# A change to a kernel

A Trainium2 kernel in raw Bass. Each change is traced through the code before it is run; then its result is given, and at the end why.

## The inputs

From the reference program:

~~~python
D_MODEL = 1024
BATCH = 1
SEQ = 512
DEPTH = 1
CHUNK = 64
Q_BLOCK = 128
PLE_DIM = 256
D_MIX = D_MODEL
D_ATTN = D_MIX // 2
D_CONV = D_MIX - D_ATTN
N_HEADS_A = 4
HEAD_DIM_V = D_ATTN // N_HEADS_A
HEAD_DIM_QK = HEAD_DIM_V // 2
CONV_WIDTH = 3
N_IN_PARTS = 8
D_IN = 4 * D_ATTN + 4 * D_CONV
EPS = 1e-6
SUBLN_EPS = 1e-5
DEPTH_2 = 2
N_A_LAYERS = DEPTH_2 // 2
N_B_LAYERS = DEPTH_2 - N_A_LAYERS
CHUNK_2 = 128
A_WIDTH = 2 * D_MODEL
A_GROUPS = 8
A_GROUP_CH = A_WIDTH // A_GROUPS
HEAD_DIM = 64
N_Q_HEADS = D_MODEL // HEAD_DIM
N_KV_HEADS = 4
Q_PER_KV = N_Q_HEADS // N_KV_HEADS
B_WIDTH = N_Q_HEADS * HEAD_DIM
KV_WIDTH = N_KV_HEADS * HEAD_DIM
WINDOW = 128
BLOCK = 128
_drawn_inputs = setup_inputs
def setup_inputs(seed=0):
    out = dict(first_inputs(seed))
    for name, value in second_inputs(seed + 1).items():
        if name != "x":
            out[name + "_2"] = value
    return out
def setup_inputs(seed=0):
    import zlib
    import numpy as np
    out = dict(_drawn_inputs(seed))
    spreads = {}
    factors = {'lambda_k1': 2.773,
     'lambda_q2': 2.922,
     'subln_gain': 13.305,
     'post_norm_gain': 8.912,
     'ple_norm_gain': 17.183,
     'a_ln_g_2': 17.826,
     'a_ln_b_2': 42.163,
     'a_b_s_2': 4.994,
     'a_pre_g_2': 2.682,
     'a_post_g_2': 4.545,
     'kv_norm_g_2': 3.906,
     'b_sinks_2': 30.096,
     'b_pre_g_2': 4.098,
     'b_post_g_2': 17.644}
    for name, (base, spread) in spreads.items():
        noise = np.random.default_rng([zlib.crc32(name.encode()), seed]).standard_normal(out[name].shape)
        drawn = base * np.exp(spread * noise) if base else spread * noise
        out[name] = __import__('jax').numpy.asarray(drawn.astype(out[name].dtype))
    for name, factor in factors.items():
        out[name] = (out[name] * factor).astype(out[name].dtype)
    return out
~~~

## The kernel

This version passes the check below. Parts that the changes do not touch are left out, as marked.

~~~python
import math
from contextlib import ExitStack
from itertools import count
import concourse.bass as bass
from concourse import mybir
P = 128
S = 512
T = S // P
D = 1024
KD = D // P
HALF = 512
NH1, DV1, DQK1 = 4, 128, 64
LAM_INIT = 0.8 - 0.6 * math.exp(0.0)
AW = 2048
KA = AW // P
NG = 8
NQ, NKV, DH = 16, 4, 64
PLE = 256
# ... lines 19 to 22 left out
UNIT = 2048
RAW = UNIT // 2
def weight_units():
# ... lines 26 to 32 left out
        for stage, n in (("c", 5), ("u", 6), ("b", 4), ("zc", 7)):
            u += [(stage, j, "F", "w_in", 0, part(n) + 256 * j)]
# ... lines 35 to 41 stand in the diff
        u += [(f"a{half}", 2 * c + kh, "T", "a_w_out_2", 8 * half + 4 * kh, 512 * c)
              for c in range(2) for kh in range(2)]
# ... lines 44 to 48 left out
UNITS = weight_units()
SLOTTED = [n for n, u in enumerate(UNITS) if u[0] != "v5"]
# ... lines 51 to 56 stand in the diff
    for _s in ("c", "u", "b", "zc"):
        JOBS1 += [(_s, 2 * _j), (_s, 2 * _j + 1)]
# ... lines 59 to 69 left out
HEADS = {("v", 0, 0, t): 2 for t in range(T)} | {("wo", 0, 0, t): 3 for t in range(T)}
HEADS |= {("gate", 1, 1, 3): 2, ("a1", 1, 1, 2): 2, ("a1", 1, 1, 3): 2}
def tensor_order():
# ... lines 73 to 95 left out
    o += [("T", "gate", 0, 0, 0)] + [("tr", "x1", 3, j) for j in range(2)]
    o += [("T", "gate", 0, 0, t) for t in range(1, T)] + [("wt", j) for j in range(2)]
    o += [("T", "gate", 0, 1, t) for t in range(2)] + [("rw", j) for j in range(2)]
# ... lines 99 to 108 stand in the diff
            o += [("s4", 2 * j + f) for f in range(2)]
        o += [("T", f"a{half}", c, kh, t) for c in range(2 - half) for kh in range(2) for t in range(T)]
# ... lines 111 to 129 left out
BLOCK = {b: n + 1 for n, b in enumerate(ORDER)}
def bank_of(b):
    kind = b[0]
    if kind == "tr":
        name, t, j = b[1:]
        return {"x": (2 * t + j) % 4, "p": 4 + j, "x1": t + 4 * j, "h": (2 * t + j) % 4,
                "n": (2 * t + j) % 4}[name]
    if kind in ("F", "Fa", "Fk"):
        s, f = b[1:]
        if s in ("z4", "u4"):
            return 4 * (f // 2 % 2) + f % 2 + 2 * (s == "u4")
        if s == "k5":
            return 6 + f
        if s in ("q5", "z5"):
            return ([("q5", 0), ("q5", 1)] + JOBS2).index((s, f)) % 3
        return [x[1:] for x in ORDER if x[0] == "F"].index((s, f)) % 4
    if kind in ("T", "Th"):
# ... lines 147 to 153 stand in the diff
            "ple": lambda t, c: t + 4 * c, "wt": lambda j: 4 + j, "rw": lambda j: 6 + j,
            "v5": lambda t: 4 + t % 2, "s5": lambda s, m: 4 + m, "t5": lambda s, kt: 6 + kt,
            "o5": lambda s: 3}[kind](*b[1:])
def opens(b):
    if b[0] == "T":
        return b[3] == 0 and b[1:] not in HEADS
    if b[0] == "Th":
# ... lines 161 to 166 stand in the diff
def previous_in_bank():
    last, before = {}, {}
    for b in ORDER:
        bank = bank_of(b)
# ... lines 171 to 175 left out
def program(nc, x, p, pre_norm_gain, w_in, lambda_q1, lambda_k1, lambda_q2, lambda_k2, subln_gain,
# ... lines 177 to 181 left out
    MATRICES = {"w_in": w_in[0], "w_out": w_out[0], "w_ple_proj": w_ple_proj[0],
# ... lines 183 to 185 left out
    with ctx:
        sb = lambda name, shape, dt=f32: ctx.enter_context(nc.sbuf_tensor(name, shape, dt))
        sem = lambda name: ctx.enter_context(nc.semaphore(name))
        raw = sb("raw", [P, 4, RAW])
        whi = sb("whi", [P, 2, UNIT], f32r)
        wlo = sb("wlo", [P, 2, UNIT], f32r)
        with nc.sbuf_tensor("zg", [P, KD, S], f32) as zg:
            pass
        actA_lo = sb("actA_lo", [P, KD, S], f32r)
        with nc.sbuf_tensor("o5", [P, KD, S], f32) as o5:
            pass
        actA_hi = sb("actA_hi", [P, KD, S], f32r)
        actB_hi, actB_lo = sb("actB_hi", [P, KD, S], f32r), sb("actB_lo", [P, KD, S], f32r)
        resid = sb("resid", [P, T, D])
        with nc.sbuf_tensor("parts", [P, 4, AW], f32r) as parts:
            pass
        big = sb("big", [P, 4, AW])
        with nc.sbuf_tensor("rests", [P, 6, HALF], f32r) as rests:
            pass
        gain = sb("gain", [P, 3, D])
# ... lines 206 to 208 left out
        with nc.sbuf_tensor("pT1", [P, HALF], f32r) as pT1:
# ... lines 210 to 225 left out
        vsum, nmu = sb("vsum", [P, T, 4]), sb("nmu", [P, 2, T])
# ... lines 227 to 231 left out
        with ExitStack() as place:
            place.enter_context(nc.sbuf_tensor("kept", [P, 2 * D + HALF], f32))
# ... lines 234 to 236 left out
        psum = [ctx.enter_context(nc.psum_tensor(f"bank{b}", [P, HALF], f32)) for b in range(8)]
# ... lines 238 to 260 left out
        def halves_of(n, c):
            w = slice(c * HALF, (c + 1) * HALF)
# ... lines 263 to 278 stand in the diff
        pe_block = sem("pe_block")
        BY_HALF = ("m1", "x2", "a", "f")
        NORMS = {n: k for k, n in enumerate(("x", "m1", "e", "x2", "ln", "a", "h3", "f"))}
# ... lines 282 to 285 left out
        hi = {n: sem(f"hi_{n}") for n in ("x", "p", "x1", "h", "n", "conv", "attn", "y4", "y5")}
        lo = {n: sem(f"lo_{n}") for n in hi}
# ... lines 288 to 301 left out
        post_scaled, x1_ready, e_copied, e_normed = (sem("post_scaled"), sem("x1_ready"),
# ... lines 303 to 308 stand in the diff
        part_copied, part_added, a_gained, h3_ready = (sem("part_copied"), sem("part_added"),
# ... lines 310 to 323 left out
        def emptied(b):
# ... lines 325 to 328 left out
            if kind == "F":
# ... lines 330 to 336 left out
                return {"za": za_gated, "c": c_copied, "u": g_made,
                        "b": b_mult, "zc": zc_gated, "z4": z4_gated, "u4": u4_gelu,
                        "z5": z5_gated}[s], f + 1
# ... lines 340 to 348 stand in the diff
            return {"sc": (scored, 2 * a + b[-1] + 1), "tw": (wt_copied, a + 1),
                    "pv": (attn_copied, a // 4 + 1), "ta": (attn_out, a + 1),
                    "ple": (squared["e"], 2 * a + b[-1] + 1), "wt": (wct_copied, a + 1),
                    "rw": (rw_copied, a + 1), "s4": (s4_scaled, a + 1), "v5": (v5_lo, a + 1),
                    "s5": (s5_scored, 4 * a + 2 * b[-1] + 2), "o5": (o5_copied, 2 * a + 2)}[kind]
        def last_block(n):
            s, j, kind = UNITS[n][:3]
            if kind == "P":
                return BLOCK["ple", T - 1, 1]
            if s == "v5":
# ... lines 359 to 377 stand in the diff
            x_load(0)
            sp.dma_start(gain[:, 0], spread(pre_norm_gain[0:1, :], D)).then_inc(gain_in[0], 16)
# ... lines 380 to 386 left out
            for n, v in enumerate((lambda_q1, lambda_k1, lambda_q2, lambda_k2)):
                sp.dma_start(lamv[:, n], spread(v[0:1, :], DQK1)).then_inc(small_in, 16)
# ... lines 389 to 399 left out
            def gain_loads():
                sp.wait_ge(pe_block, BLOCK["sc", 15, 1])
                sp.dma_start(gain[:, 1], spread(post_norm_gain[0:1, :], D)).then_inc(gain_in[1], 16)
                sp.dma_start(gain[:, 2], spread(ple_norm_gain[0:1, :], D)).then_inc(gain_in[2], 16)
                sp.dma_start(gain[:, 0], spread(a_pre_g_2[0:1, :], D)).then_inc(gain_in[0], 16)
            def ws_load():
                sp.wait_ge(conv_out, 4)
                sp.dma_start(wsr.rearrange("t (g s) -> t g s", g=NG),
                             a_w_s_2[0].rearrange("g t s -> t g s")).then_inc(ws_in, 16)
            def bs_load():
                sp.wait_ge(pe_block, BLOCK["tr", "p", 0, 1])
# ... lines 411 to 427 stand in the diff
                    sp.wait_ge(out_ready, 2 * t + c + 1)
                    sp.dma_start(out[0, t * P:(t + 1) * P, half], resid[:, t, half]).then_inc(stored, 16)
            sp.wait_ge(stored, 2 * 16 * T)
        @block.gpsimd
        def _(pool):
# ... lines 433 to 440 left out
            def root(name, t, width):
                n = NORMS[name]
                nth = next(roots)
                pool.wait_ge(squared[name], T + t + 1 if name in BY_HALF else t + 1 if name == "ln" else 2 * (t + 1))
                m = ms[:, n, t:t + 1]
                if name == "ln":
                    pool.tensor_scalar(m, ss[:, n, t, 0:1], 1.0 / width, EPS, ALU.mult, ALU.add)\
                        .then_inc(ms_ready, 1)
                else:
                    pool.tensor_scalar(m, ss[:, n, t, 0:1], ss[:, n, t, 1:2], EPS, ALU.add,
                                       ALU.add).then_inc(ms_ready, 1)
                pool.wait_ge(ms_ready, nth)
                pool.tensor_tensor(rstd[:, n, t:t + 1], m, mhalf[:, 0:1], ALU.pow).then_inc(rstd_ready[name], 1)
# ... lines 454 to 460 left out
            scaled = [0]
# ... lines 462 to 469 stand in the diff
                if s in ("q5", "z5") and not by_dve:
# ... lines 471 to 477 left out
                if u in SLOT_BEFORE:
                    pool.wait_ge(pe_block, last_block(SLOT_BEFORE[u]))
# ... lines 480 to 483 left out
                for i in range(2):
                    H, _ = halves_of(u, 2 * (n % 2) + i)
                    pool.tensor_scalar(H, src[:, i * HALF:(i + 1) * HALF], 1.0, 1.0,
                                       ALU.mult, ALU.mult).then_inc(w_hi, 1)
                for f in after.get(n - 0.5, ()):
# ... lines 489 to 495 stand in the diff
                pool.wait_ge(ws_in, 16)
# ... lines 497 to 512 left out
            after = {}
            at = lambda s, j, h: 2 * UNIT_NO[s, j] + h
# ... lines 515 to 517 left out
            after[1] = [lambda: root("x", 3, D)]
            after[at("ple", 0, 0)] = [lambda: root("m1", 0, D)]
# ... lines 520 to 527 stand in the diff
            after[at("v5", 0, 1) - 0.5] = [lambda: root("h3", 0, D), lambda: root("a", 1, D)]
            after[at("v5", 0, 1)] = [lambda: root("h3", 1, D)]
# ... lines 530 to 535 stand in the diff
            for t in range(T):
                root("f", t, D)
        @block.scalar
        def _(act):
            A = nc.scalar.activation
# ... lines 541 to 548 left out
            def turned(name, t, j):
                b = ("tr", name, t, j)
                act.wait_ge(pe_block, BLOCK[b])
                bank = psum[bank_of(b)][:, :]
# ... lines 553 to 558 stand in the diff
                act.wait_ge(x_in[t], 16)
                for c in range(2):
# ... lines 561 to 575 left out
            for f in range(4):
                act.wait_ge(pe_block, BLOCK["F", "q", f])
                for m in range(2):
                    rows = slice(m * DQK1, (m + 1) * DQK1)
# ... lines 580 to 667 left out
            def gate_out(c, t):
# ... lines 669 to 674 left out
                A(th[:, :], psum[t + 4 * c][:, :], ACT.Tanh, scale=0.5).then_inc(gate_tanh, 1)
# ... lines 676 to 681 left out
                    square_x2(t - 1, 0)
            square_x2(3, 0)
# ... lines 684 to 689 stand in the diff
            gate_out(1, 2)
            square_x2(1)
            turned_h(0)
            gate_out(1, 3)
# ... lines 694 to 713 stand in the diff
                act.wait_ge(pe_block, BLOCK["F", "z4", f])
                act.wait_ge(z4_gated, f) if f else act.wait_ge(gate_mult, 8)
                A(th[:, :], psum[bank_of(("F", "z4", f))][:, :], ACT.Tanh, scale=0.5).then_inc(z4_tanh, 1)
            def u4_out(f):
                act.wait_ge(pe_block, BLOCK["F", "u4", f])
# ... lines 719 to 831 left out
        def _(dve):
# ... lines 833 to 1023 left out
            def gate_in(c, t):
# ... lines 1025 to 1027 left out
                dve.wait_ge(e_normed, t + 1)
# ... lines 1029 to 1033 left out
                V.scalar_tensor_tensor(resid[:, t, half], acc[:, 0, :], 0.5, resid[:, t, half], ALU.mult,
                                       ALU.add).then_inc(x2_ready, 1)
            for t in range(T):
                gate_in(0, t)
# ... lines 1038 to 1043 stand in the diff
            normed("h", "x2", 0, 0, "h")
            gate_in(1, 2)
            normed("h", "x2", 1, 0, "h")
            rest_h(0)
# ... lines 1048 to 1060 stand in the diff
            def z4_in(f):
                dve.wait_ge(z4_tanh, f + 1)
                if f >= 2:
                    dve.wait_ge(lo["y4"], f - 1)
                V.scalar_tensor_tensor(acc[:, f % 2, :], th[:, :], 1.0, psum[bank_of(("F", "z4", f))][:, :],
                                       ALU.add, ALU.mult).then_inc(z4_gated, 1)
            def u4_in(f):
                dve.wait_ge(u4_gelu, f + 1)
                dve.wait_ge(z4_gated, f + 1)
                V.tensor_tensor(acc[:, f % 2, :], acc[:, f % 2, :], gcv[:, f % 2, 0:S], ALU.mult).then_inc(zu_made, 1)
# ... lines 1071 to 1122 left out
            def h3_in(t):
                dve.wait_ge(rstd_ready["a"], t + 1)
                dve.wait_ge(a_gained, 4 + t + 1)
                for c in range(2):
                    half = slice(c * HALF, (c + 1) * HALF)
                    V.scalar_tensor_tensor(resid[:, t, half], gained(c)(t), rstd[:, NORMS["a"], t:t + 1],
                                           resid[:, t, half], ALU.mult, ALU.add).then_inc(h3_ready, 1)
# ... lines 1130 to 1132 left out
            def v5_rest(t):
                dve.wait_ge(v5_hi, t + 1)
                V.tensor_tensor(v5(t, 1), psum[bank_of(("v5", t))][:, 0:256], v5(t, 0).bitcast(f32), ALU.subtract)\
                    .then_inc(v5_lo, 1)
# ... lines 1137 to 1145 stand in the diff
            for t in range(T):
                part_in(0, t)
# ... lines 1148 to 1261 left out
                V.tensor_tensor(part_(t, c), psum[bank_of(("T", "f", c, 1, t))][:, :],
                                gain[:, 1, c * HALF:(c + 1) * HALF], ALU.mult)\
# ... lines 1264 to 1266 left out
            for t in range(T):
# ... lines 1268 to 1270 left out
                for c in range(2):
                    half = slice(c * HALF, (c + 1) * HALF)
                    V.scalar_tensor_tensor(resid[:, t, half], part_(t, c), rstd[:, NORMS["f"], t:t + 1],
                                           resid[:, t, half], ALU.mult, ALU.add).then_inc(out_ready, 1)
        @block.tensor
        def _(pe):
            M = nc.tensor.matmul
            def exact(out_, whi_, wlo_, xhi_, xlo_, start, stop):
                M(out_, whi_, xhi_, start=start, stop=False)
                M(out_, whi_, xlo_, start=False, stop=False)
                return M(out_, wlo_, xhi_, start=False, stop=stop)
            def weights_of(stage, j, first_half=False):
                n = UNIT_NO[stage, j]
                pe.wait_ge(w_lo, 2 * n + (1 if first_half else 2))
                return whi[:, SLOT[n], :], wlo[:, SLOT[n], :]
            def feature_major(kind, stage, f):
                H, L = weights_of(stage, f // 2)
                aH, aL = READS[stage]
                tokens = slice(0, S)
                if stage == "k5":
                    tokens = slice(0, S // 2) if kind == "Fa" else slice(S // 2, S)
                aH, aL = aH[:, :, tokens], aL[:, :, tokens]
                out_ = psum[bank_of(("F", stage, f))][:, tokens]
                first, last = (0, KD // 2) if kind == "Fk" else (KD // 2 * ((stage, f) in JOBS2), KD)
                for k in range(first, last):
                    c = slice(k * 256 + (f % 2) * P, k * 256 + (f % 2) * P + P)
                    ins = exact(out_, H[:, c], L[:, c], aH[:, k, :], aL[:, k, :], k == 0, k == KD - 1)
                return ins
            def token_major(stage, c, kh, t, head=False):
                first = HEADS.get((stage, c, kh, t), 0)
                H, L = weights_of(stage, 2 * c + kh, head and first <= 2)
                aH, aL = READS[stage]
                bank = bank_of(("T", stage, c, kh, t))
                rows = slice(t * P, (t + 1) * P)
                for k in range(first) if head else range(first, 4):
                    w = slice(k * HALF, (k + 1) * HALF)
                    a = 4 * kh + k
# ... lines 1308 to 1313 stand in the diff
                    if name == "p":
                        src = ptok[:, k * PLE + j * P:k * PLE + (j + 1) * P]
                    elif name == "x1":
                        src = resid[:, t, (4 * j + k) * P:(4 * j + k + 1) * P]
                    else:
                        src = tok[:, t % 2, (4 * j + k) * P:(4 * j + k + 1) * P]
                    ins = nc.tensor.transpose(bank[:, k * P:(k + 1) * P], src, ident[:, :])
                return ins
            def ready(b):
# ... lines 1323 to 1333 left out
                if kind in ("F", "Fa"):
                    if s == "q":
                        pe.wait_ge(lo["x"], 2 * T)
                    if s == "k5":
                        pe.wait_ge(lo["n"], T if kind == "Fa" else 2 * T)
                if kind in ("T", "Th"):
                    c, kh, t = b[2:]
                    if s == "v":
# ... lines 1342 to 1353 stand in the diff
                    pe.wait_ge(lo["n"], 2 * (s + 1))
# ... lines 1355 to 1383 left out
            def work(b):
                kind = b[0]
                bank = psum[bank_of(b)]
                if kind == "tr":
                    return turn(*b[1:])
                if kind in ("F", "Fa", "Fk"):
# ... lines 1390 to 1395 stand in the diff
                    n = (qt + 1) * P
# ... lines 1397 to 1399 left out
                if kind == "tw":
                    for k in range(STEPS1[b[1]][1] + 1):
                        c = slice(k * P, (k + 1) * P)
                        ins = nc.tensor.transpose(bank[:, c], wgt1[:, c], ident[:, :])
                    return ins
                if kind == "pv":
                    h, qt = STEPS1[b[1]]
                    for k in range(qt + 1):
                        ins = M(bank[:, qt * P:(qt + 1) * P], wgtT1[:, k * P:(k + 1) * P],
                                tile(vtok, k)[:, h * P:(h + 1) * P], start=k == 0, stop=k == qt)
                    return ins
                if kind == "ta":
                    for k in range(T):
                        c = slice(k * P, (k + 1) * P)
                        ins = nc.tensor.transpose(bank[:, c], tile(qT, b[1])[:, c], ident[:, :])
                    return ins
                if kind == "ple":
                    t, c = b[1:]
                    H, L = weights_of("ple", 0)
                    rows = slice(t * P, (t + 1) * P)
                    for k in range(2):
                        w = slice(k * D + c * HALF, k * D + (c + 1) * HALF)
                        ins = exact(bank[:, :], actA_hi[:, k, rows], actA_lo[:, k, rows], H[:, w], L[:, w],
                                    k == 0, k == 1)
                    return ins
                if kind == "wt":
                    for k in range(4):
                        g = 4 * b[1] + k
                        ins = nc.tensor.transpose(bank[:, k * P:(k + 1) * P], wsr[:, g * P:(g + 1) * P], ident[:, :])
# ... lines 1429 to 1431 left out
                if kind == "s4":
                    f = b[1]
                    for n in range(T):
                        ins = M(bank[:, n * P:(n + 1) * P], big[:, n, f * P:(f + 1) * P],
                                wcT[:, (f // 2) * P:(f // 2 + 1) * P], start=True, stop=True)
                    return ins
                if kind == "v5":
                    t = b[1]
                    n = UNIT_NO["v5", 0]
                    pe.wait_ge(w_lo, 2 * n + 2)
                    rows = slice(t * P, (t + 1) * P)
                    for k in range(KD):
                        H, L = halves_of(n, k // 2)
                        w = slice((k % 2) * 256, (k % 2 + 1) * 256)
                        ins = exact(bank[:, 0:256], actB_hi[:, k, rows], actB_lo[:, k, rows], H[:, w], L[:, w],
                                    k == 0, k == KD - 1)
                    return ins
                if kind == "s5":
# ... lines 1450 to 1453 left out
                    for j in range(2):
# ... lines 1455 to 1457 left out
                        ins = M(out_, q, klo(g)[:, keys], start=False, stop=True)
                    return ins
                if kind == "t5":
                    i, kt = b[1:]
                    for h in range(4):
                        ins = nc.tensor.transpose(bank[:, h * P:(h + 1) * P],
# ... lines 1464 to 1497 left out
~~~

## The check

Each version is built for the chip and then run in the instruction-level simulator with its race detector on. The run must end, and the outputs must be finite and agree with the reference within bounds. A version can fail by a data race, a semaphore race, a deadlock, NaN or inf, wrong values, a read of memory that it has not written, or a refusal by the build. The simulator fills memory that was never written with NaN and refuses most reads of bytes that still belong to an earlier tile.

## Change 1, to the kernel above

~~~diff
--- before.py
+++ after.py
@@ -35,7 +35,7 @@
     u += [("wo", 2 * c + kh, "T", "w_out", 4 * kh, 512 * c) for c in range(2) for kh in range(2)]
     u += [("ple", 0, "P", "w_ple_proj", 0, 0)]
     u += [("gate", 2 * c + kh, "T", "w_ple_gate", 4 * kh, 512 * c) for c in range(2) for kh in range(2)]
-    u += [("v4", 2 * c + kh, "T", "a_w_in_2", 4 * kh, AW + 512 * c) for c in range(4) for kh in range(2)]
+    u += [("v4", q, "S", "a_w_in_2", 0, AW + 1024 * (q // 7)) for q in range(14)]
     for half in range(2):
         for j in range(4 * half, 4 * half + 4):
             u += [("z4", j, "F", "a_w_in_2", 0, 2 * AW + 256 * j), ("u4", j, "F", "a_w_in_2", 0, 256 * j)]
@@ -51,6 +51,28 @@
 SLOT = {n: k % 2 for k, n in enumerate(SLOTTED)}
 SLOT_BEFORE = {n: SLOTTED[k - 2] for k, n in enumerate(SLOTTED) if k >= 2}
 UNIT_NO = {(s, j): n for n, (s, j, *_) in enumerate(UNITS)}
+WHOLE = {n: k for k, n in enumerate(n for n, u in enumerate(UNITS) if u[2] != "S")}
+BANK7 = (4, 6, 0, 2, 4, 6, 2)
+ROOMS = {("v4", 0): "BAG", ("v4", 1): "GAB"}
+ROOM = {"A": (0, 1), "B": (2, 3), "G": (4, 5)}
+LOADS7 = (("11", 0), ("21", 1), ("12", 2), ("22", 2), ("12", 0), ("22", 1), ("22", 0), ("21", 0))
+ADDED7 = {3: (6, 7), 4: (8, 9), 6: (8, 9), 7: (8, 9)}
+OPERAND7 = (0, 1, 4, 3, 6, 5, 7)
+def landings():
+    seen, at = [0] * 10, {}
+    for n, (s, j, kind, *_) in enumerate(UNITS):
+        if kind != "S":
+            for h in range(2):
+                seen[(2 * WHOLE[n] + h) % 4] += 16
+                at[n, h] = seen[(2 * WHOLE[n] + h) % 4]
+        elif j % 7 == 0:
+            for k, (_, r) in enumerate(LOADS7):
+                for h in range(2):
+                    room = ADDED7.get(k, ROOM[ROOMS[s, j // 7][r]])[h]
+                    seen[room] += 16
+                    at[s, j // 7, k, h] = seen[room]
+    return at
+LANDED = landings()
 STEPS1 = [(h, qt) for h in range(NH1) for qt in range(T)]
 JOBS1 = [("za", f) for f in range(4)]
 for _j in range(2):
@@ -99,10 +121,9 @@
     o += [("T", "gate", 0, 1, t) for t in range(2, T)]
     turn = lambda name, t: [("tr", name, t, j) for j in range(2)]
     o += [("T", "gate", 1, 0, t) for t in range(T)] + [("T", "gate", 1, 1, t) for t in range(3)]
-    o += [("Th", "gate", 1, 1, 3)] + turn("h", 0) + [("T", "gate", 1, 1, 3)] + turn("h", 1) + [("T", "v4", 0, 0, 0)]
-    o += turn("h", 2) + [("T", "v4", 0, 0, 1)] + turn("h", 3) + [("T", "v4", 0, 0, t) for t in (2, 3)]
-    o += [("T", "v4", 0, 1, t) for t in range(T)]
-    o += [("T", "v4", c, kh, t) for c in range(1, 4) for kh in range(2) for t in range(T)]
+    o += [("Th", "gate", 1, 1, 3)] + turn("h", 0) + [("T", "gate", 1, 1, 3), ("S", "v4", 0, 0)] + turn("h", 1)
+    o += [("S", "v4", 0, 1)] + turn("h", 2) + [("S", "v4", 1, 0)] + turn("h", 3) + [("S", "v4", 1, 1)]
+    o += [("S", "v4", q, r) for q in range(2, 14) for r in range(2)]
     for half in range(2):
         for j in range(4 * half, 4 * half + 4):
             o += [("F", s, 2 * j + f) for s in ("z4", "u4") for f in range(2)]
@@ -147,7 +168,10 @@
         s, c, _, t = b[1:]
         if s == "f":
             return BANKS_F[c][t]
-        return t + 4 * (1 if s == "v" else (c + (s == "v4")) % 2)
+        return t + 4 * (1 if s == "v" else c % 2)
+    if kind == "S":
+        s, q, r = b[1:]
+        return r + BANK7[q % 7]
     if kind == "s4":
         return 4 * (b[1] // 2 % 2) + b[1] % 2
     return {"sc": lambda i, m: 4 + m, "tw": lambda i: 6, "pv": lambda i: 7, "ta": lambda h: 4,
@@ -161,6 +185,8 @@
         return b[3] == 0
     if b[0] == "F":
         return b[1] != "k5" and b[1:] not in JOBS2
+    if b[0] == "S":
+        return True
     if b[0] == "pv":
         return STEPS1[b[1]][1] == 0
     return True
@@ -263,16 +289,31 @@
             if UNITS[n][0] == "v5":
                 return v5hi[:, w], v5lo[:, w]
             return whi[:, SLOT[n], w], wlo[:, SLOT[n], w]
+        room7 = lambda s, g, r, h: (lambda n: raw[:, n, :] if n < 4 else gain[:, n - 3, :])(ROOM[ROOMS[s, g][r]][h])
+        out_v4 = lambda t, c: big[:, t, c * HALF:(c + 1) * HALF]
+        hT = lambda j: big[:, :, D + j * HALF:D + (j + 1) * HALF]
+        s7 = lambda act, i: act[:, 2 * i:2 * i + 2, :].rearrange("p a (b c) -> p (a b) c", b=2)
+        def quarter7(s, g, nth, h):
+            _, _, _, name, _, c0 = UNITS[UNIT_NO[s, 7 * g]]
+            quarter, r = LOADS7[nth]
+            k = 4 * (quarter[0] == "2") + 2 * h
+            c = c0 + HALF * (quarter[1] == "2")
+            src = MATRICES[name][k * P:(k + 2) * P, c:c + HALF].rearrange("(k p) c -> p k c", p=P)
+            return room7(s, g, r, h).rearrange("p (k c) -> p k c", k=2), src, raw_in[ADDED7.get(nth, ROOM[ROOMS[s, g][r]])[h]]
+        def of_product(s, q, h):
+            n = UNIT_NO[s, q]
+            w = slice(h * RAW, (h + 1) * RAW)
+            return room7(s, q // 7, LOADS7[OPERAND7[q % 7]][1], h), whi[:, SLOT[n], w], wlo[:, SLOT[n], w]
         ACTS = {"x": (actA_hi, actA_lo), "p": (actA_hi, actA_lo), "x1": (actA_hi, actA_lo),
                 "h": (actB_hi, actB_lo), "n": (actB_hi, actB_lo)}
         READS = {**dict.fromkeys(("q", "k", "v", "za", "b", "c", "u", "zc"), (actA_hi, actA_lo)),
                  "wo": (actB_hi, actB_lo), "gate": (actA_hi, actA_lo),
-                 **dict.fromkeys(("v4", "z4", "u4"), (actB_hi, actB_lo)),
+                 **dict.fromkeys(("z4", "u4"), (actB_hi, actB_lo)),
                  "a0": (actA_hi, actA_lo), "a1": (actA_hi, actA_lo),
                  **dict.fromkeys(("v5", "k5", "q5", "z5"), (actB_hi, actB_lo)),
                  "f": (actA_hi, actA_lo)}
         x_in = [sem(f"x_in{t}") for t in range(T)]
-        raw_in = [sem(f"raw_in{n}") for n in range(4)]
+        raw_in = [sem(f"raw_in{n}") for n in range(6)] + [sem(f"{n}_added{h}") for n in ("t3", "t") for h in range(2)]
         small_in, gain_in = sem("small_in"), [sem(f"gain_in{g}") for g in range(3)]
         p_in, ws_in, bs_in, stored = sem("p_in"), sem("ws_in"), sem("bs_in"), sem("stored")
         dve_scaled, w_scaled, w_hi, w_lo = sem("dve_scaled"), sem("w_scaled"), sem("w_hi"), sem("w_lo")
@@ -303,6 +344,8 @@
                                                      sem("e_copied"), sem("e_normed"))
         wct_copied, rw_copied = sem("wct_copied"), sem("rw_copied")
         gate_tanh, gate_mult, x2_ready = sem("gate_tanh"), sem("gate_mult"), sem("x2_ready")
+        w7_hi, w7_lo, x7_kept, c7_made = sem("w7_hi"), sem("w7_lo"), sem("x7_kept"), sem("c7_made")
+        s7_made, s7_hi, s7_lo = sem("s7_made"), sem("s7_hi"), sem("s7_lo")
         v_gelu, mu_step, v_normed = sem("v_gelu"), sem("mu_step"), sem("v_normed")
         z4_tanh, z4_gated, u4_gelu, zu_made = sem("z4_tanh"), sem("z4_gated"), sem("u4_gelu"), sem("zu_made")
         s4_bias, s4_scaled, y4_made = sem("s4_bias"), sem("s4_scaled"), sem("y4_made")
@@ -340,9 +383,15 @@
             if kind == "T":
                 s, c, _, t = b[1:]
                 return {"v": (v_copied, t + 1), "wo": (post_scaled, 2 * t + c + 1),
-                        "gate": (gate_tanh, 4 * c + t + 1), "v4": (v_gelu, 4 * c + t + 1),
+                        "gate": (gate_tanh, 4 * c + t + 1),
                         "a0": (part_copied, 4 * c + t + 1), "a1": (part_added, 4 * c + t + 1),
                         "f": (f_gained, 4 * c + t + 1)}[s]
+            if kind == "S":
+                _, q, r = b[1:]
+                g = q // 7
+                if q % 7 == 0:
+                    return x7_kept, 2 * g + r + 1
+                return c7_made, 14 * g + r + {1: 1, 2: 9, 3: 7, 4: 3, 5: 11, 6: 13}[q % 7]
             a = b[1]
             if kind == "t5":
                 return (pt_lo[1], a + 1) if b[2] else (pt_lo[0], kt0_steps(a))
@@ -359,19 +408,56 @@
                 return BLOCK["v5", T - 1]
             if kind == "F":
                 return BLOCK["F", s, 2 * j + 1]
+            if kind == "S":
+                return BLOCK["S", s, j, 1]
             return max(BLOCK["T", s, j // 2, j % 2, t] for t in range(T))
         block = ctx.enter_context(nc.Block())
         @block.sync
         def _(sp):
             def load_half(n):
                 s, j, kind, name, k0, c0 = UNITS[n // 2]
-                if n >= 4:
-                    sp.wait_ge(w_lo, n - 3)
+                r = 2 * WHOLE[n // 2] + n % 2
+                if s == "z4" and j == 0:
+                    sp.wait_ge(w7_lo, 2 * 10 + n % 2 + 1)
+                elif s == "u4" and j == 0:
+                    sp.wait_ge(w7_lo, 2 * 12 + n % 2 + 1)
+                elif r >= 4:
+                    sp.wait_ge(w_lo, r - 3)
                 tiles, cols = {"F": (4, 256), "T": (2, 512), "P": (1, 1024)}[kind]
                 k = k0 + tiles * (n % 2)
                 src = MATRICES[name][k * P:(k + tiles) * P, c0:c0 + cols].rearrange("(k p) c -> p k c", p=P)
-                dst = raw[:, n % 4, :].rearrange("p (k c) -> p k c", k=tiles)
-                sp.dma_start(dst, src).then_inc(raw_in[n % 4], 16)
+                dst = raw[:, r % 4, :].rearrange("p (k c) -> p k c", k=tiles)
+                sp.dma_start(dst, src).then_inc(raw_in[r % 4], 16)
+            def load7(s, g, nth, h):
+                dst, src, landed = quarter7(s, g, nth, h)
+                sp.dma_start(dst, src).then_inc(landed, 16)
+            def loads_v4():
+                before = 2 * WHOLE[UNIT_NO["gate", 3]]
+                for h in range(2):
+                    sp.wait_ge(w_lo, before - 1 + h)
+                    load7("v4", 0, 0, h)
+                sp.wait_ge(x1_ready, T)
+                sp.wait_ge(e_normed, T)
+                for h in range(2):
+                    load7("v4", 0, 2, h)
+                for h in range(2):
+                    sp.wait_ge(w_lo, before + 1 + h)
+                    load7("v4", 0, 1, h)
+                for h in range(2):
+                    sp.wait_ge(w7_lo, 2 * 1 + h + 1)
+                    load7("v4", 0, 5, h)
+                for h in range(2):
+                    sp.wait_ge(w7_lo, 2 * 3 + h + 1)
+                    load7("v4", 1, 0, h)
+                for h in range(2):
+                    sp.wait_ge(w7_lo, 2 * 5 + h + 1)
+                    load7("v4", 1, 1, h)
+                for h in range(2):
+                    sp.wait_ge(w7_lo, 2 * 6 + h + 1)
+                    load7("v4", 1, 2, h)
+                for h in range(2):
+                    sp.wait_ge(w7_lo, 2 * 8 + h + 1)
+                    load7("v4", 1, 5, h)
             spread = lambda row, n: row.to_broadcast([P, n])
             def x_load(t):
                 sp.dma_start(resid[:, t], x[0, t * P:(t + 1) * P, :]).then_inc(x_in[t], 16)
@@ -411,17 +497,19 @@
                 sp.dma_start(bsB[:, :], spread(a_b_s_2[0:1].rearrange("a g t -> a (g t)"), NG * P))\
                   .then_inc(bs_in, 16)
             def apost_load():
-                sp.wait_ge(e_normed, T)
+                sp.wait_ge(w7_lo, 2 * 13 + 2)
                 sp.dma_start(gain[:, 2], spread(a_post_g_2[0:1, :], D)).then_inc(gain_in[2], 16)
             def bpost_load():
-                sp.wait_ge(x1_ready, T)
+                sp.wait_ge(w7_lo, 2 * 13 + 1)
                 sp.dma_start(gain[:, 1], spread(b_post_g_2[0:1, :], D)).then_inc(gain_in[1], 16)
             late = {UNIT_NO["wo", 0]: gain_loads, UNIT_NO["za", 0]: p_load, UNIT_NO["wo", 3]: ws_load,
-                    UNIT_NO["ple", 0]: bs_load, UNIT_NO["v4", 2]: apost_load, UNIT_NO["v4", 4]: bpost_load}
+                    UNIT_NO["ple", 0]: bs_load, UNIT_NO["z4", 1]: apost_load, UNIT_NO["z4", 2]: bpost_load,
+                    UNIT_NO["v4", 0]: loads_v4}
             for n in range(4, 2 * len(UNITS)):
                 if n % 2 == 0 and n // 2 in late:
                     late[n // 2]()
-                load_half(n)
+                if n // 2 in WHOLE:
+                    load_half(n)
             for t in range(T):
                 for c in range(2):
                     half = slice(c * HALF, (c + 1) * HALF)
@@ -462,8 +550,9 @@
             def split_half(n):
                 u = n // 2
                 s, kind = UNITS[u][0], UNITS[u][2]
-                src = raw[:, n % 4, :]
-                pool.wait_ge(raw_in[n % 4], 16 * (n // 4 + 1))
+                nth = 2 * WHOLE[u] + n % 2
+                src = raw[:, nth % 4, :]
+                pool.wait_ge(raw_in[nth % 4], LANDED[u, n % 2])
                 by_dve = 0 <= n - 2 * UNIT_NO["v5", 0] < 8
                 if by_dve:
                     pool.wait_ge(dve_scaled, 4 * (n - 2 * UNIT_NO["v5", 0] + 1))
@@ -489,7 +578,7 @@
                     f()
                 for i in range(2):
                     H, L = halves_of(u, 2 * (n % 2) + i)
-                    pool.wait_ge(w_hi, 2 * n + i + 1)
+                    pool.wait_ge(w_hi, 2 * nth + i + 1)
                     ins = pool.tensor_tensor(L, src[:, i * HALF:(i + 1) * HALF], H.bitcast(f32), ALU.subtract)
                 ins.then_inc(w_lo, 1)
             def mask_ws():
@@ -520,8 +609,18 @@
             after[at("ple", 0, 1)] = [lambda t=t: root("m1", t, D) for t in range(1, T)]
             after[at("gate", 1, 0)] = [lambda t=t: root("e", t, D) for t in range(T)]
             after[at("gate", 0, 1)] = [mask_ws]
-            after[at("v4", 0, 1) - 0.5] = [lambda: root("x2", 0, D)]
-            after[at("v4", 0, 1)] = [lambda t=t: root("x2", t, D) for t in range(1, T)]
+            def add_load(g, nth):
+                q = {4: 0, 6: 2, 7: 4}.get(nth)
+                for h in range(2):
+                    dst, src, landed = quarter7("v4", g, nth, h)
+                    if q is None:
+                        pool.wait_ge(quarter7("v4", g, 2, h)[2], LANDED["v4", g, 2, h])
+                    else:
+                        pool.wait_ge(w7_lo, 14 * g + 2 * q + h + 1)
+                    pool.dma_start(dst, src, accum_op=ALU.add).then_inc(landed, 16)
+            after[at("gate", 3, 1)] = [lambda: add_load(0, 3), lambda: add_load(0, 4)]
+            after[at("gate", 3, 1)] += [lambda t=t: root("x2", t, D) for t in range(T)]
+            after[at("gate", 3, 1)] += [lambda g=g, n=n: add_load(g, n) for g in range(2) for n in (3, 4, 6, 7)[2 - 2 * g:]]
             after[at("u4", 0, 1)] = [lambda t=t: root("ln", t, AW) for t in range(T)]
             after[at("q5", 1, 0)] = [make_dist]
             after[at("v5", 0, 0)] = [lambda: root("a", 0, D)]
@@ -530,6 +629,8 @@
             after[at("k5", 0, 0)] = [lambda: root("a", 2, D)]
             after[at("k5", 0, 1)] = [lambda: root("h3", 2, D), lambda: root("a", 3, D), lambda: root("h3", 3, D)]
             for n in range(2 * len(UNITS)):
+                if n // 2 not in WHOLE:
+                    continue
                 split_half(n)
                 for f in after.get(n, ()):
                     f()
@@ -553,6 +654,8 @@
                 if name == "p":
                     A(actA_hi[:, j, :], bank, ACT.Copy).then_inc(hi[name], 1)
                 else:
+                    if name == "h":
+                        A(hT(j)[:, :, t * P:(t + 1) * P], bank.rearrange("p (k c) -> p k c", k=4), ACT.Copy)
                     A(ACTS[name][0][:, 4 * j:4 * j + 4, t * P:(t + 1) * P],
                       bank.rearrange("p (k c) -> p k c", k=4), ACT.Copy).then_inc(hi[name], 1)
             def square_x(t):
@@ -684,6 +787,24 @@
             def turned_h(t):
                 for j in range(2):
                     turned("h", t, j)
+            def hi_v4(q):
+                g, m = divmod(q, 7)
+                act.wait_ge(pe_block, last_block(SLOT_BEFORE[UNIT_NO["v4", q]]))
+                for h in range(2):
+                    src, H, _ = of_product("v4", q, h)
+                    act.wait_ge(quarter7("v4", g, OPERAND7[m], h)[2], LANDED["v4", g, OPERAND7[m], h])
+                    A(H, src, ACT.Copy).then_inc(w7_hi, 1)
+            def sum_hi(i):
+                act.wait_ge(s7_made, i + 1)
+                A(s7(actA_hi, i), hT(1 - (i == 1))[:, :, S // 2:S], ACT.Copy).then_inc(s7_hi, 1)
+            def keep_v4(q, r):
+                act.wait_ge(pe_block, BLOCK["S", "v4", q, r])
+                A(out_v4(2 + r, 2 * (q // 7)), psum[bank_of(("S", "v4", q, r))][:, :], ACT.Copy).then_inc(x7_kept, 1)
+            def gelu_v4(g, t, c, nth):
+                act.wait_ge(c7_made, 14 * g + nth)
+                A(out_v4(t, 2 * g + c), out_v4(t, 2 * g + c), ACT.Gelu_apprx_tanh,
+                  accum_out=vsum[:, t, 2 * g + c:2 * g + c + 1]).then_inc(v_gelu, 1)
+            hi_v4(0)
             gate_out(1, 0)
             gate_out(1, 1)
             square_x2(0)
@@ -694,20 +815,42 @@
             square_x2(2)
             turned_h(1)
             square_x2(3)
+            hi_v4(1)
             turned_h(2)
+            keep_v4(0, 0)
+            keep_v4(0, 1)
             turned_h(3)
+            for q in range(1, 14):
+                g, m = divmod(q, 7)
+                if q < 13:
+                    hi_v4(q + 1)
+                if 1 <= q <= 4:
+                    sum_hi(q - 1)
+                if m == 0:
+                    for r in range(2):
+                        keep_v4(q, r)
+                    for r in range(2):
+                        gelu_v4(0, 2 + r, 1, 9 + r)
+                if q == 8:
+                    for r in range(2):
+                        gelu_v4(0, r, 1, 11 + r)
+                    for r in range(2):
+                        gelu_v4(0, 2 + r, 0, 13 + r)
+                if m == 3:
+                    for r in range(2):
+                        gelu_v4(g, r, 0, 1 + r)
+            for r in range(2):
+                gelu_v4(1, 2 + r, 1, 9 + r)
+            for r in range(2):
+                gelu_v4(1, r, 1, 11 + r)
+            for r in range(2):
+                gelu_v4(1, 2 + r, 0, 13 + r)
             def ln_square(t):
                 act.wait_ge(mu_step, 2 * (t + 1))
                 if t:
                     act.wait_ge(squared["ln"], t)
                 A(tok[:, :, :].rearrange("p a b -> p (a b)"), big[:, t, :], ACT.Square,
                   bias=nmu[:, 1, t:t + 1], accum_out=ss[:, NORMS["ln"], t, 0:1]).then_inc(squared["ln"], 1)
-            for c in range(4):
-                for t in range(T):
-                    b = ("T", "v4", c, 1, t)
-                    act.wait_ge(pe_block, BLOCK[b])
-                    A(big[:, t, c * HALF:(c + 1) * HALF], psum[bank_of(b)][:, :], ACT.Gelu_apprx_tanh,
-                      accum_out=vsum[:, t, c:c + 1]).then_inc(v_gelu, 1)
             for t in range(T):
                 ln_square(t)
             def z4_out(f):
@@ -1038,6 +1181,37 @@
             def rest_h(t):
                 for j in range(2):
                     rest("h", t, j)
+            def lo_v4(q):
+                for h in range(2):
+                    src, H, L = of_product("v4", q, h)
+                    dve.wait_ge(w7_hi, 2 * q + h + 1)
+                    V.tensor_tensor(L, src, H.bitcast(f32), ALU.subtract).then_inc(w7_lo, 1)
+            def act_sum(i):
+                upper, lower = slice(0, S // 2), slice(S // 2, S)
+                a11, a12, a21, a22 = hT(0)[:, :, upper], hT(1)[:, :, upper], hT(0)[:, :, lower], hT(1)[:, :, lower]
+                if i == 0:
+                    dve.wait_ge(hi["h"], 2 * T)
+                else:
+                    dve.wait_ge(s7_lo, i)
+                place, first, second, op = ((a22, a21, a22, ALU.subtract), (a21, a11, a21, ALU.subtract),
+                                            (a22, a22, a11, ALU.subtract), (a22, a12, a22, ALU.add))[i]
+                V.tensor_tensor(place, first, second, op).then_inc(s7_made, 1)
+            def act_sum_lo(i):
+                dve.wait_ge(s7_hi, i + 1)
+                V.tensor_tensor(s7(actA_lo, i), hT(1 - (i == 1))[:, :, S // 2:S], s7(actA_hi, i).bitcast(f32),
+                                ALU.subtract).then_inc(s7_lo, 1)
+            def combine(g, m, place, other, op, waits):
+                for r in range(2):
+                    t, c = place
+                    u, d = other
+                    dve.wait_ge(pe_block, BLOCK["S", "v4", 7 * g + m, r])
+                    if waits:
+                        dve.wait_ge(c7_made, 14 * g + waits + r)
+                    else:
+                        dve.wait_ge(x7_kept, 2 * g + r + 1)
+                    V.tensor_tensor(out_v4(t + r, 2 * g + c), psum[bank_of(("S", "v4", 7 * g + m, r))][:, :],
+                                    out_v4(u + r, 2 * g + d), op).then_inc(c7_made, 1)
+            lo_v4(0)
             gate_in(1, 0)
             gate_in(1, 1)
             dve.wait_ge(gain_in[0], 32)
@@ -1048,13 +1222,34 @@
             gate_in(1, 3)
             rest_h(1)
             normed("h", "x2", 2, 0, "h")
+            lo_v4(1)
             rest_h(2)
             normed("h", "x2", 3, 0, "h")
             rest_h(3)
+            for q in range(1, 14):
+                g, m = divmod(q, 7)
+                if m == 5:
+                    combine(g, 4, (2, 0), (2, 0), ALU.add, 0)
+                    combine(g, 2, (0, 1), (2, 0), ALU.subtract, 3)
+                    combine(g, 3, (2, 0), (2, 0), ALU.add, 3)
+                if 1 <= q <= 4:
+                    act_sum(q - 1)
+                if q < 13:
+                    lo_v4(q + 1)
+                if 1 <= q <= 4:
+                    act_sum_lo(q - 1)
+                if m == 0:
+                    combine(0, 6, (2, 0), (2, 0), ALU.add, 7)
+                if m == 2:
+                    combine(g, 1, (0, 0), (2, 0), ALU.add, 0)
+                if m == 6:
+                    combine(g, 2, (2, 1), (2, 0), ALU.subtract, 7)
+                    combine(g, 5, (0, 1), (0, 1), ALU.add, 5)
+            combine(1, 6, (2, 0), (2, 0), ALU.add, 7)
             dve.wait_ge(bs_in, 16)
             V.tensor_scalar(bsB[:, :], bsB[:, :], 0.5, None, ALU.mult).then_inc(cols_scaled, 1)
             for t in range(T):
-                dve.wait_ge(v_gelu, 12 + t + 1)
+                dve.wait_ge(v_gelu, 14 if t < 2 else 16)
                 V.tensor_reduce(nmu[:, 0, t:t + 1], vsum[:, t, :], AX.X, ALU.add).then_inc(mu_step, 1)
                 dve.wait_ge(mu_step, 2 * t + 1)
                 V.tensor_scalar(nmu[:, 1, t:t + 1], nmu[:, 0, t:t + 1], -1.0 / AW, None, ALU.mult).then_inc(mu_step, 1)
@@ -1137,9 +1332,10 @@
             def scale_rows(j):
                 n = 2 * UNIT_NO["v5", 0] + j
                 g = kvg if j < 4 else bg
-                dve.wait_ge(raw_in[n % 4], 16 * (n // 4 + 1))
+                nth = 2 * WHOLE[n // 2] + n % 2
+                dve.wait_ge(raw_in[nth % 4], LANDED[n // 2, n % 2])
                 for k in range(4):
-                    w = raw[:, n % 4, k * 256:(k + 1) * 256]
+                    w = raw[:, nth % 4, k * 256:(k + 1) * 256]
                     V.tensor_scalar(w, w, g[:, 4 * (n % 2) + k:4 * (n % 2) + k + 1], None, ALU.mult)\
                         .then_inc(dve_scaled, 1)
             dve.wait_ge(gain_in[2], 32)
@@ -1308,6 +1504,19 @@
                     ins = exact(psum[bank][:, :], aH[:, a, rows], aL[:, a, rows], H[:, w], L[:, w],
                                 kh == 0 and k == 0, kh == 1 and k == 3)
                 return ins
+            def seven(s, q, r):
+                m, n = q % 7, UNIT_NO[s, q]
+                bank = psum[bank_of(("S", s, q, r))][:, :]
+                for k in range(4):
+                    if m in (2, 3, 4, 5):
+                        aH, aL = (s7(act, m - 2)[:, k, r * P:(r + 1) * P] for act in (actA_hi, actA_lo))
+                    else:
+                        rows = slice((r + 2 * (m == 6)) * P, (r + 2 * (m == 6) + 1) * P)
+                        aH, aL = (act[:, k + 4 * (m > 0), rows] for act in (actB_hi, actB_lo))
+                    w = slice(k * HALF, (k + 1) * HALF)
+                    pe.wait_ge(w7_lo, 2 * q + k // 2 + 1)
+                    ins = exact(bank, aH, aL, whi[:, SLOT[n], w], wlo[:, SLOT[n], w], k == 0, k == 3)
+                return ins
             def turn(name, t, j):
                 bank = psum[bank_of(("tr", name, t, j))]
                 for k in range(4):
@@ -1342,12 +1551,19 @@
                         pe.wait_ge(lo["x"], 2 * t + 1 + kh)
                     if s == "wo":
                         pe.wait_ge(*((lo["attn"], NH1 - (kind == "Th")) if kh == 0 else (lo["conv"], 4)))
-                    if s in ("gate", "v4"):
-                        pe.wait_ge(lo["x1" if s == "gate" else "h"], 2 * t + 1 + kh)
+                    if s == "gate":
+                        pe.wait_ge(lo["x1"], 2 * t + 1 + kh)
                     if s in ("a0", "a1"):
                         pe.wait_ge(lo["y4"], KD * int(s[1]) + 4 * (kh + 1))
                     if s == "f":
                         pe.wait_ge(lo["y5"], 4 * (kh + 1))
+                if kind == "S":
+                    q, r = b[2:]
+                    g, m = divmod(q, 7)
+                    if m in (2, 3, 4, 5):
+                        pe.wait_ge(s7_lo, m - 1)
+                    else:
+                        pe.wait_ge(lo["h"], {0: 2 * r + 1, 1: 2 * r + 2, 6: 2 * (2 + r) + 2}[m])
                 if kind == "ple":
                     pe.wait_ge(lo["p"], 2)
                 if kind == "v5":
@@ -1390,6 +1606,8 @@
                     return feature_major(*b)
                 if kind in ("T", "Th"):
                     return token_major(*b[1:], head=kind == "Th")
+                if kind == "S":
+                    return seven(*b[1:])
                 if kind == "sc":
                     i, m = b[1:]
                     h, qt = STEPS1[i]
~~~

### Trace

1. Hunks in order.
- `weight_units`: the eight `v4` units of kind `T` become fourteen of kind `S`.
- `WHOLE`, `BANK7`, `ROOMS`, `LOADS7`, `ADDED7`, `OPERAND7`, `LANDED`: tables for a seven-product scheme, with operands in `raw` 0..3 and `gain` 1, 2.
- `tensor_order`, `bank_of`, `opens`: `S` blocks on banks `r + BANK7[q % 7]`.
- Helpers `room7`, `out_v4`, `hT`, `s7`, `quarter7`, `of_product`; `raw_in` grows to ten; new semaphores `w7_*`, `x7_kept`, `c7_made`, `s7_*`.
- `emptied`, `last_block`: `S` cases.
- sync: the raw ring counts by `WHOLE`; `loads_v4`; `apost_load` and `bpost_load` move.
- gpsimd: `split_half` counts by `WHOLE`, skips `S`, and accumulating DMAs `add_load` appear.
- scalar: `hT` copies, `hi_v4`, `sum_hi`, `keep_v4`, `gelu_v4`.
- vector: `lo_v4`, `act_sum`, `act_sum_lo`, `combine`; new `v_gelu` thresholds; `scale_rows` by `WHOLE`.
- tensor: `seven`, its waits in `ready`, its call in `work`.

2. Is the algebra right? Products: M0=A11·B11, M1=A12·B21, M2=(A21−A22)(B11+B12), M3=(A11−A21)(B12+B22), M4=(A21−A22−A11)(B11+B12+B22), M5=(A12+A21−A22−A11)B22, M6=A22(sum of all four). With U2=M4+M0 and U3=M3+U2, the combines give C11=M1+M0, C12=M2−U2+M5, C22=M2−U3, C21=M6+U3. These expand to the wanted quarters, so the values would be right.

3. Do the `c7_made` counts match? DVE order per group: m1 gives 1,2; m4 3,4; first m2 5,6; m3 7,8; second m2 9,10; m5 11,12; m6 13,14. The waits 3, 3, 7, 5, 7 plus `r`, and the `emptied` table `{1: 1, 2: 9, 3: 7, 4: 3, 5: 11, 6: 13}`, name those numbers. `v_gelu` reaches 14 with rows 0 and 1 of the last column and 16 with the rest, which agrees with `14 if t < 2 else 16`.

4. Are the activation sums ordered? `act_sum(0)` waits `hi["h"]` at 2*T = 8. Each later one waits `s7_lo` at i, which follows both readers of the previous in-place sum. `actA_hi` is overwritten only after `tr h 3`, which PE executes after the last `gate` matmul. `keep_v4(7, r)` overwrites part of `hT(0)` after PE block q=7, which follows q=5, which waited `s7_lo` at 4. The chain holds. Whether other tiles lived in `big` when `hT` is first written is in left-out lines.

5. Are the rooms reused safely? The parts before `v4` appear to be 25 units, though some listing lines are left out. On that count `gate` 3 is whole unit 24 in raw 0,1 and `gate` 2 is in raw 2,3. Load 0 (room B) waits `w_lo` 47+h and load 1 (room A) waits 49+h, which fit. `add_load(0, 4)` waits `w7_lo` h+1, after product 0's low part was taken. The Trainium skill's DMA page warns that an accumulate must not overlap another access of its bytes; the waits on `LANDED` or `w7_lo` precede each one. `z4` 0 into B waits product 10, and `u4` 0 into A waits product 12, each the last reader of its room. No overlap appears.

6. Do the first `S` blocks progress? ACT `hi_v4(0)` waits for the last `gate(1,0)` block and for load 0. DVE `lo_v4(0)` follows. ACT `hi_v4(1)` comes after `square_x2(3)` and before `turned_h(2)`; PE needs it only at block `("S", "v4", 1, 0)`. A middle trip, q=5: DVE does m4, m2, m3, then `lo_v4(6)`; ACT's `hi_v4(6)` waits block q=4 and add 7, which waits q=4's low part. No cycle there. Last trip, q=13: DVE combines, and ACT finishes the gelus without a new `hi_v4`.

7. Who counts `w_lo` now? It is incremented once per half in `split_half` by `ins.then_inc(w_lo, 1)`, and the loop has `if n // 2 not in WHOLE: continue`. So the fourteen `S` units add nothing to `w_lo`; their low parts raise `w7_lo`. The sync engine's `load_half` was renumbered with `r = 2 * WHOLE[n // 2] + n % 2`, and the pool's `w_hi` wait with `nth`. Was PE renumbered?

8. `weights_of` is printed and lies in no hunk:
`n = UNIT_NO[stage, j]`
`pe.wait_ge(w_lo, 2 * n + (1 if first_half else 2))`
`UNIT_NO` numbers all of `UNITS`, the `S` units included. For every unit before `v4` this equals `WHOLE`, so the early stages run. For `("z4", 0)`, `UNIT_NO` is `WHOLE` + 14. With 25 units before, n = 39, so PE waits for `w_lo` at 80. When `z4` 0's two halves are split, the count is 2*25 + 2 = 52. Whatever the exact number of earlier units, the excess is 28.

9. Can pool run far enough ahead to supply 28 extra increments, that is 14 later units? The `whi`/`wlo` slots are two, `SLOT[n]` being `k % 2`. Pool waits `pe_block` as `pool.wait_ge(pe_block, last_block(SLOT_BEFORE[u]))`. `z4` 0 needs `v4` 12 finished and `u4` 0 needs `v4` 13 finished; both can happen, taking `w_lo` to 54. The next unit, `z4` 1, has `SLOT_BEFORE` equal to `z4` 0, whose `last_block` is `BLOCK["F", "z4", 1]`. PE reaches `z4` only after its own wait for 80. Pool therefore waits on PE while PE waits on pool. The exemption `SLOTTED` makes is for `v5` alone, and pool issues in program order, so it never gets to `v5`.

10. Could anything else raise `w_lo`? No printed increment does: `lo_v4` increments `w7_lo`, and `scale_rows` increments `dve_scaled`. `feature_major` calls `weights_of(stage, f // 2)` without `first_half`, so it takes the 2n+2 form. The `v5` branch, `pe.wait_ge(w_lo, 2 * n + 2)` with `UNIT_NO["v5", 0]`, has the same old numbering but is never reached.

11. Weighing: the sums, rooms, banks and counters of the new scheme close where the lines are printed. The stale `w_lo` threshold in `weights_of` stops PE at the first `z4` block on every schedule, with pool blocked on `z4` 1 and nothing left to advance either. A race from unseen uses of `big` is only possible, while this stop is certain. The forecast is a deadlock.

Verdict before the run: it deadlocks (chance of passing: 3 in 100).

### Result

The version deadlocked.

~~~text
DeadlockException: Deadlock detected!
simulate(): machine quiescent with 50 timeline(s) still parked — deadlock:
  core 0 I-2230: parked on SemWait { wait: SyncWait { sync_type: semaphore, id: 126, ant_name: Some("pe_block"), wait_mode: sem_ge_imm, wait_value: Some(212), wait_reg: None }, receive_overhead_ns: 4 }
  core 0 I-229: parked on SemWait { wait: SyncWait { sync_type: semaphore, id: 125, ant_name: Some("w_lo"), wait_mode: sem_ge_imm, wait_value: Some(55), wait_reg: None }, receive_overhead_ns: 0 }
  core 0 I-3555: parked on SemWait { wait: SyncWait { sync_type: semaphore, id: 219, ant_name: Some("z4_tanh"), wait_mode: sem_ge_imm, wait_value: Some(1), wait_reg: None }, receive_overhead_ns: 7 }
  core 0 I-6926: parked on SemWait { wait: SyncWait { sync_type: semaphore, id: 125, ant_name: Some("w_lo"), wait_mode: sem_ge_imm, wait_value: Some(80), wait_reg: None }, receive_overhead_ns: 29 }
[cut]
~~~

## Trying a fix

Step 8 found it: the `w_lo` wait at 80 on I-6926 is `weights_of` at `z4` 0 with `n` 39. By step 9 the count stands at 54, below sync's 55. Thresholds need `WHOLE`, also in step 10's `v5` branch. The message is cut after four waits.

~~~diff
--- before.py
+++ after.py
@@ -1478,5 +1478,5 @@
             def weights_of(stage, j, first_half=False):
                 n = UNIT_NO[stage, j]
-                pe.wait_ge(w_lo, 2 * n + (1 if first_half else 2))
+                pe.wait_ge(w_lo, 2 * WHOLE[n] + (1 if first_half else 2))
                 return whi[:, SLOT[n], :], wlo[:, SLOT[n], :]
             def feature_major(kind, stage, f):
@@ -1657,5 +1657,5 @@
                     t = b[1]
                     n = UNIT_NO["v5", 0]
-                    pe.wait_ge(w_lo, 2 * n + 2)
+                    pe.wait_ge(w_lo, 2 * WHOLE[n] + 2)
                     rows = slice(t * P, (t + 1) * P)
                     for k in range(KD):
~~~

Both PE waits now count only the units that raise `w_lo`: `z4` 0 needs 52, which the pool reaches before it waits for `z4` 1's slot. Slots still go by `UNIT_NO`, which is right, and earlier stages keep their thresholds. No semaphore or memory is added. The remaining risk is a fault after `z4` that the stop hid: another stale count in a left-out line, a race over `big`, or a value out of bounds. The printed counts favour a pass. Chance of passing: 77 in 100.

The patched version passed the check.

The pass confirms that PE's stale `w_lo` thresholds caused the stop, and that no later stage fails in the simulator; the patched version was not run on a chip. It cures the fault: each wait now names the count its halves reach. It adds no order and gives up no part of the change. The `v5` hunk was not tested alone, so its need rests on the arithmetic. The printed code shows no other place to mend.

## Why change 1 failed

A threshold on a counting semaphore has to be numbered by the increments that are really made. The rule comes from the code's own counts. Before the change pool split every unit, so numbering by `UNIT_NO` matched the count of splits and protected both waits. A chip would hang too: the Trainium skill's hang guide lists unsatisfiable semaphore waits as a cause.

The trace in hindsight. The forecast was right, by the real cause, and steps 7 to 9 decided it. The printed wait of 80 settles the count of 25 earlier units, which steps 5 and 8 took from a listing with gaps. Step 4 left earlier uses of `big` open as left-out lines; the passing run showed no race there in the simulator. Step 10's second stale wait, in `v5`, is mended in the patched version.

To carry over. When some units of a list stop incrementing a shared semaphore, recompute every threshold on it, in unchanged functions too: here pool and sync were renumbered by `WHOLE` while PE's waits still used `UNIT_NO`.
